# A change to a kernel

A Trainium2 kernel in raw Bass. Each change is traced through the code before it is run; then its result is given, and at the end why.

## The inputs

From the reference program:

~~~python
D_MODEL = 1024
BATCH = 1
SEQ = 256
DEPTH = 1
N_FOX_HEADS = 8
FOX_HEAD_DIM = 64
FOX_WIDTH = N_FOX_HEADS * FOX_HEAD_DIM
N_DIFF_HEADS = 4
DIFF_QK_DIM = 64
DIFF_V_DIM = 2 * DIFF_QK_DIM
DIFF_QK_WIDTH = N_DIFF_HEADS * 2 * DIFF_QK_DIM
DIFF_WIDTH = N_DIFF_HEADS * DIFF_V_DIM
MIX_WIDTH = FOX_WIDTH + DIFF_WIDTH
IN_SIZES = (FOX_WIDTH, FOX_WIDTH, FOX_WIDTH, N_FOX_HEADS,
            DIFF_QK_WIDTH, DIFF_QK_WIDTH, DIFF_WIDTH)
IN_WIDTH = sum(IN_SIZES)
IN_SPLITS = tuple(int(v) for v in np.cumsum(IN_SIZES)[:-1])
ROPE_THETA = 500000.0
ROPE_DIM = DIFF_QK_DIM // 4
D_FF = 2816
FFN_RESIDUAL_WEIGHT = 0.5
Q_BLOCK = 128
RMS_EPS = 1e-6
HG_HEADS = 8
HG_DK = 128
HG_DV = 128
HG_WIDTH = HG_HEADS * HG_DK
HG_CHUNK = 64
AT_HEADS = 8
AT_DH = 128
AT_WIDTH = AT_HEADS * AT_DH
MOBA_BLOCK = 256
MOBA_TOPK = 3
Q_CHUNK = 16
REL_BUCKETS = 32
REL_MAX_DIST = 128
D_FF_2 = -(-8 * D_MODEL // (3 * 256)) * 256
N_BRANCH = 2
NORM_EPS = 1e-6
IN_COLS = sum(IN_SIZES_2)
def setup_inputs(seed=0):
    out = dict(first_inputs(seed))
    for name, value in second_inputs(seed + 1).items():
        if name != "x":
            out[name + "_2"] = value
    return out
def setup_inputs(seed=0):
    import zlib
    import numpy as np
    out = dict(_drawn_inputs(seed))
    spreads = {}
    factors = {'ffn1_post_g': 3.858,
     'mix_post_g': 3.547,
     'fox_forget_b': 8.0,
     'diff_lambda_q1': 8.0,
     'diff_subln_g': 4.626,
     'ffn2_pre_g': 5.476,
     'ffn2_post_g': 7.928,
     'attn_norm_g_2': 5.625,
     'hg_out_norm_g_2': 8.0,
     'q_norm_g_2': 8.0,
     'k_norm_g_2': 8.0,
     'rel_bias_table_2': 5.003,
     'ffn_norm_g_2': 5.363}
    for name, (base, spread) in spreads.items():
        noise = np.random.default_rng([zlib.crc32(name.encode()), seed]).standard_normal(out[name].shape)
        drawn = base * np.exp(spread * noise) if base else spread * noise
        out[name] = __import__('jax').numpy.asarray(drawn.astype(out[name].dtype))
    for name, factor in factors.items():
        out[name] = (out[name] * factor).astype(out[name].dtype)
    return out
~~~

## The kernel

This version passes the check below. Parts that the changes do not touch are left out, as marked.

~~~python
from contextlib import ExitStack
import numpy as np
import concourse.bass as bass
from concourse import mybir
F32 = mybir.dt.float32
F32R = mybir.dt.float32r
BF16 = mybir.dt.bfloat16
U8 = mybir.dt.uint8
ALU = mybir.AluOpType
ACT = mybir.ActivationFunctionType
AX = mybir.AxisListType.X
P = 128
S = 256
TT = S // P
D = 1024
# ... lines 16 to 19 left out
BLK = 512
RING = 3
PIECE = 2048
# ... lines 23 to 31 left out
TOEP = 384
AUG = 64 + 2
FQ, FK, FV, DQ, DK, DV, MIX = 0, 8 * AUG, 16 * AUG, 16 * AUG + 512, 16 * AUG + 1024, 16 * AUG + 1536, 16 * AUG + 2048
HQ, HF, HI, HG, AQ, AK, AV, G0, G1 = (1024 * n for n in range(9))
PROJ = 9 * 1024
# ... lines 37 to 51 left out
FILLS = [DIFF_FIRST if u == T_WOUT else BY_HALF if u in (T_FFN1, T_WOUT2) else BY_TILE for u in range(9)]
C_ID, C_TRI, C_ONES, C_MASK, C_COS, C_SIN = 0, 128, 256, 384, 512, 528
C_END = 544
HG_FIRST, HG_LEAD, MOBA_FIRST = 24, 2, 54
MOBA_Q_SQUARES = [46, 47]
WIN_GROUPS = [1, 0]
DIFF_FROM, DIFF_LEAD, DIFF_BEHIND = 12, (4, 2), (5, 2, 2)
FOX_LEAD = (3, 3)
FOX_BEHIND = {4: (1, 2), 5: (1, 1), 6: (1, 1), 7: (1, 0)}
BY_B, BY_J = [(0, 0), (0, 1), (1, 0), (1, 1)], [(0, 0), (1, 0), (0, 1), (1, 1)]
LEVELS = [1, 2, 4, 8, 16, 32, 64]
R_LAM, R_FB, R_END = 0, 256, 264
G_TURN, G_QG, G_KG, G_GAM, G_END = 0, 72, 73, 74, 90
def constants():
    c = np.zeros((P, C_END), np.float32)
    row, col = np.arange(P)[:, None], np.arange(P)[None, :]
    c[:, C_ID:C_ID + P] = row == col
    c[:, C_TRI:C_TRI + P] = row <= col
    c[:, C_ONES:C_ONES + P] = 1.0
    c[:, C_MASK:C_MASK + P] = np.where(col > row, MASKED, 0.0)
    inv = np.float32(ROPE_THETA) ** (-np.arange(0, 16, 2, dtype=np.float32) / np.float32(16))
    ang = np.arange(S, dtype=np.float32)[:, None] * inv[None, :].astype(np.float32)
# ... lines 74 to 82 stand in the diff
    large = exact + (np.log(nf / exact) / np.log(REL_MAX_DIST / exact) * (REL_BUCKETS - exact)).astype(np.int32)
    bucket = np.where(dist < exact, dist, np.minimum(large, REL_BUCKETS - 1))
    hot = (np.arange(REL_BUCKETS)[:, None] == bucket[None, :]).astype(np.float32)
    return c, lv, hot
def per(ap, m):
    n = ap.shape[1]
    return ap.rearrange("p (k o) -> p k o", o=1).to_broadcast([ap.shape[0], n, m])
def build(nc, x_d, wg_d, wu_d, wd_d, win_d, wout_d, win2_d, whg_d, wat_d, wout2_d,
          fixed_d, rows_d, post_d, rel_d, level_d, hot_d, out_d, row_d, skew_d):
    with ExitStack() as ctx:
        def sb(name, shape, dt=F32):
            return ctx.enter_context(nc.sbuf_tensor(name, shape, dt))
        def sem(name):
            return ctx.enter_context(nc.semaphore(name))
        x = sb("x", [P, TT, D])
        raw = sb("raw", [P, RING, PIECE])
        whi = sb("whi", [P, RING, PIECE], F32R)
        wlo = sb("wlo", [P, RING, PIECE], F32R)
        act_hi = sb("act_hi", [P, KT, S], F32R)
        act_lo = sb("act_lo", [P, KT, S], F32R)
# ... lines 103 to 109 stand in the diff
        mask16 = sb("mask16", [P, P], BF16)
        xs = sb("xs", [P, TT, D])
        tmp = sb("tmp", [P, 2, BLK])
        junk = sb("junk", [P, D], BF16)
        post = sb("post", [P, D])
        with nc.sbuf_tensor("proj_rounded", [P, TT, PROJ], F32R) as proj_rounded:
            pass
        proj = sb("proj", [P, TT, PROJ])
        fgw = sb("fgw", [P, KT, 8])
        fgw_hi = sb("fgw_hi", [P, KT, 8], F32R)
        fgw_lo = sb("fgw_lo", [P, KT, 8], F32R)
        lf = sb("lf", [P, 5, TT, 8])
        lb = sb("lb", [P, 8, 8])
        lam = sb("lam", [P, 8])
        sums = sb("sums", [P, 62])
        post_ms = sb("post_ms", [P, TT])
        ms = sb("ms", [P, 32])
        rstd = sb("rstd", [P, 60])
        mhalf = sb("mhalf", [P, 32])
        warm = sb("warm", [P, 5])
        mx = sb("mx", [P, 8])
        nmx = sb("nmx", [P, 8])
        den = sb("den", [P, 4])
        rden = sb("rden", [P, 12])
# ... lines 134 to 140 stand in the diff
        e_sb = sb("att_e", [P, 2, 3 * P])
        pT_sb = sb("att_pT", [P, 2, 3 * P])
        dec_sb = sb("att_dec", [P, 2, 3 * P])
        qd_sb = dec_sb[:, :, :].rearrange("p a n -> p (a n)")[:, 0:2 * S].rearrange("p (a n) -> p a n", a=2)
        acc = ctx.enter_context(nc.psum_tensor("acc", [P, TT, 2, BLK], F32))
        gu = ctx.enter_context(nc.psum_tensor("gu", [P, TT, BLK], F32))
        tp = ctx.enter_context(nc.psum_tensor("tp", [P, 2, BLK], F32))
        def block_banks(g):
            b = g - 6
            if b < 6:
                return [gu, acc[:, 0, :, :], acc[:, 1, :, :], acc[:, 0, :, :], tp, acc[:, 0, :, :]][g] if b < 0 else \
# ... lines 152 to 157 stand in the diff
        tri = cst[:, C_TRI:C_TRI + P]
        ones = cst[:, C_ONES:C_ONES + P]
        x_in = [sem(f"x_in{i}") for i in range(2 * TT)]
        part_in = [sem(f"part_in{i}") for i in range(4)]
        part_hi, part_lo, warm_ready, fixed_in = sem("part_hi"), sem("part_lo"), sem("warm_ready"), sem("fixed_in")
        head_in, bias_parts_in, tail_in = sem("head_in"), sem("bias_parts_in"), sem("tail_in")
        raw_in = [sem(f"raw_in{s}") for s in range(RING)]
        hi_ready, lo_ready, piece_used = sem("hi_ready"), sem("lo_ready"), sem("piece_used")
        row_product, row_copied, row_padded = sem("row_product"), sem("row_copied"), sem("row_padded")
        row_out, rows_spread, bias_in, post_in = sem("row_out"), sem("rows_spread"), sem("bias_in"), sem("post_in")
        dve_setup, act_setup = sem("dve_setup"), sem("act_setup")
        src_ready, turn_full, turn_scaled = sem("src_ready"), sem("turn_full"), sem("turn_scaled")
        act_hi_ready, act_lo_ready = sem("act_hi_ready"), sem("act_lo_ready")
        row_sums, head_squares, head_sums = sem("row_sums"), sem("head_squares"), sem("head_sums")
        rstd_ready, pool_step, dve_step = sem("rstd_ready"), sem("pool_step"), sem("dve_step")
        post_gained = sem("post_gained")
        sil_ready, h_ready, hT_full = sem("sil_ready"), sem("h_ready"), sem("hT_full")
        hT_hi_ready, hT_lo_ready = sem("hT_hi_ready"), sem("hT_lo_ready")
        acc_bank, gu_first, x_half, post_mean = sem("acc_bank"), sem("gu_first"), sem("x_half"), sem("post_mean")
        evac_a, evac_d = sem("evac_a"), sem("evac_d")
        gate_rows, gate_copied = sem("gate_rows"), sem("gate_copied")
        gate_product, gate_abs, gate_log = sem("gate_product"), sem("gate_abs"), sem("gate_log")
# ... lines 180 to 189 left out
        hg_q, hg_k, hg_tot, hg_prod, hg_copied = (
            sem("hg_q"), sem("hg_k"), sem("hg_tot"), sem("hg_prod"), sem("hg_copied"))
# ... lines 192 to 215 left out
        turned = acc[:, 1, :, :]
# ... lines 217 to 228 left out
        def wout_banks(b):
            return (acc[:, 0, :, :], tp)[b]
        def total(m, t, b):
            return wout_banks(b)[:, t, :] if m == 1 else acc[:, t, b, :]
# ... lines 233 to 246 left out
        def win_place(b, t):
            if b < 3:
                return proj[:, t, DQ + b * BLK:DQ + (b + 1) * BLK]
            if b < 5:
                return heads(proj[:, t, (b - 3) * 8 * AUG:(b - 2) * 8 * AUG], 8)[:, :, 0:64]
            return proj[:, t, FV:FV + BLK]
        def fill_bank(u, i):
            if u == T_WOUT:
                return (gu if i < 2 else acc[:, 1, :, :])[:, i % 2, :]
            return {T_FFN2: acc[:, 1, :, :], T_WHG: acc[:, 1, :, :], T_WAT: gu, T_WOUT2: gu}.get(u, tp)[:, i % 2, :]
        def turned_place(u, t, h):
            if u in (T_WHG, T_WOUT2):
                return [heads(proj_rounded[:, t, col + h * BLK:col + (h + 1) * BLK], 4) for col in (HF, HG)]
# ... lines 260 to 267 left out
        for name in ("pre0", "post0", "pre1", "diff", "post1", "pre2", "post2", "pre3", "moba_q", "moba_k", "hg",
# ... lines 269 to 273 left out
            else:
                norms += [(name, t, 10 + 8 * t, 8, 1 / 128) if name == "hg" else
                          (name, t, t + (POST if name[:4] == "post" else 0), 1, 1 / D) for t in range(TT)]
        def norm_n(name, t=0):
            return [(m, a) for m, a, *_ in norms].index((name, t)) + 1
        def row_n(name, t, b=0):
            order = [("pre0", 0, 0), ("pre0", 1, 0)]
            for m in range(4):
                if m < 3:
                    order += [(f"post{m}", a, c) for a in range(TT) for c in range(2)]
# ... lines 284 to 296 left out
        def tot_of(n, t):
# ... lines 298 to 302 left out
            return post[:, t * 512 + at:t * 512 + at + (1024 >> n)]
        @block.sync
        def _(sp):
            def load(k, r, parts):
                if k >= RING:
                    sp.wait_ge(lo_ready, k - RING + 1 + 3 * r)
                for dst, src in parts:
                    sp.dma_start(dst, src).then_inc(raw_in[k % RING], 16)
            def gate_up(f, k, r, c, j):
                dst = raw[:, k % RING, :].rearrange("p (k n) -> p k n", k=4)
                load(k, r, [(dst[:, :, w * FC:(w + 1) * FC],
                             m.rearrange("(k p) n -> p k n", p=P)[:, 4 * j:4 * j + 4, bass.ds(c * FC, FC)])
                            for w, m in enumerate((wg_d[f], wu_d[f]))])
            def down(f, k, r, c):
                dst = raw[:, k % RING, :].rearrange("p (k n) -> p k n", k=2)
                load(k, r, [(dst[:, w, :], wd_d[f][bass.ds(c * FC + w * P, P), :]) for w in range(2)])
# ... lines 319 to 321 left out
            def half_piece(j, a):
                dst = raw[:, j, :].rearrange("p (k n) -> p k n", k=4)
                for w, m in enumerate((wg_d[0], wu_d[0])):
                    sp.dma_start(dst[:, 2 * a:2 * a + 2, w * FC:(w + 1) * FC],
# ... lines 326 to 352 left out
            def wide(w, k, r, col, j):
                dst = raw[:, k % RING, :].rearrange("p (k n) -> p k n", k=4)
                src = w.rearrange("(k p) n -> p k n", p=P)
                load(k, r, [(dst[:, 2 * a:2 * a + 2, :], src[:, 4 * j + 2 * a:4 * j + 2 * a + 2, bass.ds(col, BLK)])
# ... lines 357 to 364 left out
            def post_gain(m):
# ... lines 366 to 369 left out
                sp.dma_start(post[:, :], post_d[m:m + 1, :].to_broadcast([P, D])).then_inc(post_in, 16)
# ... lines 371 to 393 left out
        def _(pe):
# ... lines 395 to 424 left out
            def fill(u, i, src):
# ... lines 426 to 429 left out
                for a in range(4):
                    mm = pe.transpose(fill_bank(u, i)[:, a * P:(a + 1) * P], src(t, 4 * h + a), idn)
                mm.then_inc(turn_full, 1)
            def fills(u, src, *which):
                for i in which:
                    fill(u, i, src)
# ... lines 436 to 442 left out
            def warm_up(n):
                for _ in range(n):
                    pe.matmul(acc[:, 1, 1, :], junk[:, 0:P], junk[:, 0:BLK], start=True, stop=True)
# ... lines 446 to 502 left out
            def from_proj(col):
                return lambda t, k: proj[:, t, col + k * P:col + (k + 1) * P]
            def ffn(f, n0, u_next):
# ... lines 506 to 515 left out
                def down(k, r, hT, first, t):
# ... lines 517 to 519 left out
                    for a in range(2):
                        for b in range(2):
                            mm = three(acc[:, t, b, :], *hT(a, t), w_hi[:, a, b * BLK:(b + 1) * BLK],
# ... lines 523 to 525 left out
                def last_down(k, t):
# ... lines 527 to 529 left out
                    for b in range(2):
                        for a in range(2):
                            mm = three(acc[:, t, b, :], *of_last(a, t), w_hi[:, a, b * BLK:(b + 1) * BLK],
# ... lines 533 to 574 left out
            def turn_qk(p):
                kind, i = pair(p)
                for n in range(2):
                    for h in range(1 if kind == 1 else 2):
                        for t in range(TT):
                            if kind == 0:
                                src = proj[:, t, ((FQ, FK)[n] + (2 * i + h) * AUG):((FQ, FK)[n] + (2 * i + h + 1) * AUG)]
                            else:
                                col = (DQ, DK)[n] + i * P if kind == 1 else (AQ, AK)[n] + i * S + h * P
                                src = proj[:, t, col:col + P]
                            mm = pe.transpose(turned[0:src.shape[1], n, h * S + t * P:h * S + (t + 1) * P], src, idn)
# ... lines 586 to 614 left out
            def values(p):
# ... lines 616 to 618 left out
                for h in range(2):
                    wid = 64 if kind == 0 else P
                    col = (FV + i * P + 64 * h, DV + i * P, AV + i * S + h * P)[kind]
                    v = [proj[:, t, col:col + wid] for t in range(TT)]
# ... lines 623 to 676 left out
                        turn_qk(p + 2)
                    values(p)
                    products(FOX_BEHIND[p][1])
            def q_at(t, h):
                return proj[:, t, HQ + h * P:HQ + (h + 1) * P]
            def k_at(t, h):
                return proj[:, t, HF + h * P:HF + (h + 1) * P]
            def hg_turn(t):
                if t:
                    pe.wait_ge(hg_sig, t)
                    pe.wait_ge(hg_q0, t)
                for n, col in enumerate((HF, HQ)):
                    for h in range(8):
                        mm = pe.transpose(acc[:, n, h // 4, h % 4 * P:(h % 4 + 1) * P],
                                          proj[:, t, col + h * P:col + (h + 1) * P], idn)
                    mm.then_inc(hg_turned, 1)
            def hg_level(n, t):
                if n == 0:
                    pe.wait_ge(hg_q0, TT)
                    pe.wait_ge(hg_k, t + 1)
                else:
# ... lines 698 to 710 stand in the diff
                pe.wait_ge(hg_q, TT * n + 1)
                pe.wait_ge(hg_k, TT * n + 1)
                pe.wait_ge(hg_copied, TT * n + 1)
                for h in range(8):
                    mm = pe.matmul(acc[:, 0, h // 4, h % 4 * P:(h % 4 + 1) * P], k_at(0, h), q_at(1, h),
                                   start=True, stop=True)
                mm.then_inc(hg_prod, 1)
            def hg_values(t):
                pe.wait_ge(hg_copied, TT * len(LEVELS) + t + 1)
                pe.wait_ge(hg_cross, 1)
                for h in range(8):
# ... lines 722 to 729 stand in the diff
                block_half(n0, g0, h0)
                for p in range(p0, p0 + 4):
                    here = laid(p, 2 * h0)
                    scores(p)
                    quarters(n0, g0, here[0])
                    turn_weights(p)
                    quarters(n0, g0, here[1])
                    weights_read(p)
                    if p < p0 + 3:
                        turn_qk(p + 1)
                    values(p)
                    quarters(n0, g0, here[2])
            first_block()
            pe.wait_ge(bias_parts_in, 16 * 2)
            pe.matmul(acc[0:8, 0, 0, 0:S], rel[:, :], hot[:, :], start=True, stop=True).then_inc(row_product, 1)
            ffn(0, N_FFN1, T_WIN)
            start_block(T_WIN, N_WIN, block_banks(0))
            pe.wait_ge(dve_setup, 1)
            for f in range(KT):
                hi, lo = act_hi[:, f, :], act_lo[:, f, :]
                pe.matmul(tp[0:8, 0, 0:S], fgw_hi[:, f, :], hi, start=f == 0, stop=False)
# ... lines 751 to 801 left out
            for n in range(len(LEVELS) + 1):
# ... lines 803 to 823 left out
            for t in range(TT):
                if t:
                    filled(T_WHG, 4)
                for j in range(2):
                    half(N_WHG + j, 0, acc[:, :, 0, :], j, t, T_WHG)
            for j in range(2):
                for t in range(TT):
                    half(N_WHG + 2 + j, 0, acc[:, :, 1, :], j, t, T_WHG)
# ... lines 832 to 850 left out
            for b in range(2):
                for t in range(TT):
                    half(N_WOUT2 + b, 0, acc[:, :, b, :], 0, t, T_WOUT2)
# ... lines 854 to 857 left out
            for b in range(2):
                half(N_WOUT2 + 2 + b, 0, acc[:, :, b, :], 1, 0, T_WOUT2).then_inc(acc_bank, 1)
            half(N_WOUT2 + 2, 0, acc[:, :, 0, :], 1, 1, T_WOUT2)
            half(N_WOUT2 + 3, 0, acc[:, :, 1, :], 1, 1, T_WOUT2, tiles=[0])
            turn_x_half(T_FFN3, 0)
            half(N_WOUT2 + 3, 0, acc[:, :, 1, :], 1, 1, T_WOUT2, tiles=[1])
            turn_x_half(T_FFN3, 1)
            half(N_WOUT2 + 3, 0, acc[:, :, 1, :], 1, 1, T_WOUT2, tiles=[2, 3])
# ... lines 866 to 868 left out
        def _(act):
            def hi(k, r=0):
# ... lines 871 to 875 left out
                act.activation(split_weights(k)[0], raw[:, k % RING, :], ACT.Copy).then_inc(hi_ready, 1)
            def fills(u, *which):
                if u in TURN_AFTER:
                    act.wait_ge(piece_used, TURN_AFTER[u])
                for i in which:
                    f = turn_n(u) + i
                    act.wait_ge(turn_scaled, f + 1)
                    act.activation(turned_place(u, *FILLS[u][i])[0], heads(tmp[:, f % 2, :], 4), ACT.Copy)\
# ... lines 884 to 893 left out
            def acc_sums(m, t, b):
                await_bank(act, m, t, b)
                act.wait_ge(row_sums, row_n(f"post{m}", t, b) - 1)
# ... lines 897 to 919 left out
            def ffn(f, n0, n1):
# ... lines 921 to 935 left out
                def hidden(k, r, c):
# ... lines 937 to 939 left out
                    act.activation(hT_hi[:, :, :], tp[:, 0, :].rearrange("p (a n) -> p a n", a=2), ACT.Copy)\
# ... lines 941 to 970 left out
                for t in range(TT):
                    act.wait_ge(hT_full, h1 + NC + t)
                    act.activation(last_hT(act_hi, t), heads(tp[:, t, :], 2)[:, :, t * P:(t + 1) * P], ACT.Copy)\
                       .then_inc(hT_hi_ready, 1)
            def evac(g, used, dst):
                act.wait_ge(piece_used, used)
                src = block_banks(g)[:, 0, :]
                act.activation(dst, heads(src, 8) if len(dst.shape) == 3 else src, ACT.Copy, scale=rstd[:, 0:1])\
# ... lines 979 to 990 left out
            def q_out(p):
                kind = pair(p)[0]
                act.wait_ge(qkT_full, p + 1)
                if kind == 1:
                    act.activation(qd_sb[0:64, 0, :], turned[0:64, 0, 0:S], ACT.Copy, scale=FOX_SCALE)
                    act.activation(qd_sb[64:P, 1, :], turned[64:P, 0, 0:S], ACT.Copy, scale=FOX_SCALE).then_inc(qT_ready, 1)
                else:
                    r = AUG if kind == 0 else P
                    act.activation(q_sb[0:r, :, :], heads(turned[0:r, 0, :], 2), ACT.Copy,
                                   scale=FOX_SCALE if kind == 0 else cols[:, G_QG:G_QG + 1]).then_inc(qT_ready, 1)
            def exps(p):
# ... lines 1002 to 1005 left out
                src = logits(p)
                for h in range(2):
                    lt = late(p)[:, h * S:(h + 1) * S] if p < 8 else src[:, h, 0:S]
                    el = early(p)[:, h * P:(h + 1) * P] if p < 8 else src[:, h, S:3 * P]
# ... lines 1010 to 1014 left out
            def weights_out(p):
# ... lines 1016 to 1018 left out
                act.activation(pT_sb[:, 0, :], turned[:, 0, 0:3 * P], ACT.Copy).then_inc(pT_a, 1)
            def diff_and_fox():
                def squares(i):
                    act.wait_ge(o_out, i + 1)
                    for t in range(TT):
                        src = proj[:, t, MIX + BLK + i * P:MIX + BLK + (i + 1) * P]
                        n = 2 * i + t
                        ins = act.activation(junk[:, n * P:(n + 1) * P], src, ACT.Square, accum_out=sums[:, 2 + n:3 + n])
                    ins.then_inc(head_sums, 1)
# ... lines 1028 to 1090 left out
            def first_hi(j, a, n):
                cut = slice(a * BLK, (a + n) * BLK)
                act.wait_ge(part_in[2 * j + a // 2], 32)
                act.activation(split_weights(j)[0][:, cut], raw[:, j, cut], ACT.Copy)\
                   .then_inc(hi_ready if a + n == 4 else part_hi, 1)
            def first_setup():
                act.wait_ge(row_product, 1)
                act.activation(proj[0:8, 0, 0:S], acc[0:8, 0, 0, 0:S], ACT.Copy).then_inc(row_copied, 1)
# ... lines 1099 to 1101 left out
                act.wait_ge(tail_in, 16 * 3)
                act.activation(fgw_hi[:, :, :], fgw[:, :, :], ACT.Copy).then_inc(act_setup, 1)
# ... lines 1104 to 1119 left out
            act.dma_start(skew_d.rearrange("(p h n) -> p h n", p=P, h=8),
                          row_d.rearrange("(o h) n -> o h n", o=1).to_broadcast([P, 8, TOEP])).then_inc(rows_spread, 16)
# ... lines 1122 to 1151 left out
            for t in range(TT):
                z, q = (acc[:, n, :, :].rearrange("p b n -> p (b n)") for n in range(2))
                act.wait_ge(hg_turned, 2 * t + 1)
                act.activation(xs[:, t, :], z, ACT.Sigmoid)
                act.activation(proj[:, t, HF:HF + D], z, ACT.Sigmoid, scale=-1.0).then_inc(hg_sig, 1)
                act.wait_ge(hg_turned, 2 * t + 2)
                act.activation(proj[:, t, HQ:HQ + D], q, ACT.Copy, scale=HG_SCALE).then_inc(hg_q0, 1)
                after(N_WIN2, 6, HG_FIRST + 1 + 4 * t)
                if t == 0:
                    after(N_WIN2, 6, HG_FIRST + 3)
            after(N_WIN2, 6, HG_FIRST + 7)
            h = HG_FIRST + 8
            n = TT * (len(LEVELS) + 1)
            for _ in range(n):
                after(N_WIN2, 6, h)
                if h in MOBA_Q_SQUARES:
                    t = MOBA_Q_SQUARES.index(h)
                    act.wait_ge(hg_k, 2 * TT)
                    act.wait_ge(hg_tot, 2 * TT)
                    act.wait_ge(evac_a, 16)
                    act.wait_ge(evac_d, 16)
                    act.activation(xs[:, t, :], proj[:, t, AQ:AQ + D], ACT.Square).then_inc(head_squares, 1)
                h += 1
# ... lines 1175 to 1181 stand in the diff
                act.activation(xs[:, t, :], proj[:, t, AK:AK + D], ACT.Square).then_inc(head_squares, 1)
            after(N_WIN2, 6, h)
            for t in range(TT):
                act.wait_ge(hg_o, t + 1)
                act.wait_ge(head_sums, head_n("moba_k", t))
                act.activation(xs[:, t, :], acc[:, t, :, :].rearrange("p b n -> p (b n)"), ACT.Square)\
                   .then_inc(head_squares, 1)
                after(N_WIN2, 6, h + 1 + t)
            for t in range(TT):
                after(N_WIN2, 6, h + 3 + t)
                act.activation(proj[:, t, HF:HF + D], proj[:, t, HG:HG + D], ACT.Sigmoid).then_inc(hg_gate, 1)
            load_table(2, ACT.Exp)
            for h in range(h + 5, MOBA_FIRST - 1):
                after(N_WIN2, 6, h)
            left = attention_between(8, N_WIN2, 6, MOBA_FIRST)
            for h in left:
                next_hi(N_WIN2, 6, h)
            fills(T_WHG, 0, 1)
            fills(T_WHG, 2, 3)
            after(N_WIN2, 6, 71)
            act.wait_ge(evac_d, 24)
# ... lines 1203 to 1221 left out
        def _(pool):
            steps = [0]
            def link(ins):
                steps[0] += 1
                ins.then_inc(pool_step, 1)
                pool.wait_ge(pool_step, steps[0])
            def norm(name, tile=None):
                for m, t, col, n, inv in norms:
                    if m != name or tile not in (None, t):
                        continue
                    if name[:2] == "po":
                        pool.wait_ge(post_mean, TT * int(name[4:]) + t + 1)
                        pool.tensor_tensor(rstd[:, col:col + 1], post_ms[:, t:t + 1], mhalf[:, 0:1], ALU.pow)\
                            .then_inc(rstd_ready, 1)
                        continue
                    if name[:2] == "pr":
                        pool.wait_ge(row_sums, row_n(name, t))
                    else:
                        pool.wait_ge(head_sums, head_n(name, t))
                    link(pool.tensor_scalar(ms[:, 0:n], sums[:, col:col + n], inv, EPS, ALU.mult, ALU.add))
                    pool.tensor_tensor(rstd[:, col:col + n], ms[:, 0:n], mhalf[:, 0:n], ALU.pow).then_inc(rstd_ready, 1)
                    pool.wait_ge(rstd_ready, norm_n(name, t))
            def norms_between(m):
                if m < 3:
                    norm(f"post{m}")
                norm(f"pre{m + 1}")
            link(pool.memset(mhalf[:, :], -0.5))
            pool.wait_ge(part_in[3], 32)
            for dst, src in ((hot[:, :], hot_d), (rel[:, :], rel_d)):
                pool.dma_start(dst, src).then_inc(bias_parts_in, 16)
            with nc.allow_non_contiguous_dma(reason="eight columns"):
# ... lines 1253 to 1259 stand in the diff
            pool.wait_ge(evac_d, 2)
            for t in range(TT):
                qk = proj[:, t, DQ:DQ + D].rearrange("p (g n) -> p g n", g=16)
                x1, x2 = qk[:, :, 0:8], qk[:, :, 8:16]
                c, s = (cst[:, C + 8 * t:C + 8 * t + 8].rearrange("p (o n) -> p o n", o=1).to_broadcast([P, 16, 8])
                        for C in (C_COS, C_SIN))
                part = [xs[:, 0, BLK + n * P:BLK + (n + 1) * P].rearrange("p (g n) -> p g n", g=16) for n in range(4)]
                pool.tensor_tensor(part[0], x1, c, ALU.mult)
                pool.tensor_tensor(part[1], x2, s, ALU.mult)
                pool.tensor_tensor(part[2], x2, c, ALU.mult)
                link(pool.tensor_tensor(part[3], x1, s, ALU.mult))
                pool.tensor_tensor(x1, part[0], part[1], ALU.subtract)
                link(pool.tensor_tensor(x2, part[2], part[3], ALU.add))
            pool.nop().then_inc(roped, 1)
            norm("diff")
            norms_between(1)
            norms_between(2)
            for n in range(2, len(LEVELS) + 2):
                m = 2 ** (n - 2)
                for t in range(TT if n <= len(LEVELS) else 1):
                    pool.wait_ge(hg_tot, TT * (n - 2) + t + 1)
                    pool.wait_ge(hg_prod, TT * (n - 1) + t + 1)
                    k = proj[:, t, HF:HF + D].rearrange("p (b two m) -> p b two m", two=2, m=m)[:, :, 0, :]
                    tot = tot_of(n - 2, t).rearrange("p (b two) -> p b two", two=2)[:, :, 1:2]
                    pool.tensor_tensor(k, k, tot.to_broadcast([P, D // (2 * m), m]), ALU.mult).then_inc(hg_k, 1)
            norm("moba_q")
            norm("moba_k")
            for t in range(TT):
                v = heads(proj[:, t, AK:AK + D], 8)
                ins = pool.tensor_tensor(v, v, per(rstd[:, 42 + 8 * t:50 + 8 * t], P), ALU.mult)
            ins.then_inc(moba_normed, 1)
            pool.wait_ge(hg_o, TT)
            pool.wait_ge(rows_spread, 16)
            for t in range(TT):
                pool.dma_start(heads(proj[:, t, HI:HI + D], 8),
# ... lines 1295 to 1299 left out
        def _(dve):
            steps = [0]
            def link(ins):
                steps[0] += 1
                ins.then_inc(dve_step, 1)
# ... lines 1305 to 1309 left out
            def half_lo(k, b):
                dve.wait_ge(hi_ready, k + 1)
                w_hi, w_lo = (w[:, b * PIECE // 2:(b + 1) * PIECE // 2] for w in split_weights(k))
                ins = dve.tensor_tensor(w_lo, raw[:, k % RING, b * PIECE // 2:(b + 1) * PIECE // 2], w_hi.bitcast(F32),
                                        ALU.subtract)
                if b:
                    ins.then_inc(lo_ready, 1)
            def fill_scaled(u, i):
# ... lines 1318 to 1322 left out
                dve.tensor_tensor(heads(tmp[:, f % 2, :], 4), heads(fill_bank(u, i), 4),
                                  per(cols[:, at:at + 4], P), ALU.mult).then_inc(turn_scaled, 1)
            def fill_rest(u, i):
# ... lines 1326 to 1328 left out
                dve.tensor_tensor(rest, heads(tmp[:, f % 2, :], 4), hi.bitcast(F32), ALU.subtract)\
# ... lines 1330 to 1342 left out
            def gained(m, t, b):
                if t == 0 and b == 0:
                    dve.wait_ge(post_in, 16 * (m + 1))
                dve.wait_ge(row_sums, row_n(f"post{m}", t, b))
                dve.scalar_tensor_tensor(out=columns(xs, t, b), in0=total(m, t, b), scalar=32.0 if m == 1 else 16.0,
                                         in1=post[:, b * BLK:(b + 1) * BLK], op0=ALU.mult, op1=ALU.mult)\
                   .then_inc(post_gained, 1)
            def mean(m, t):
                at = POST + 2 * t
                dve.wait_ge(row_sums, row_n(f"post{m}", t, 1))
                dve.scalar_tensor_tensor(out=post_ms[:, t:t + 1], in0=sums[:, at:at + 1], scalar=EPS * D,
                                         in1=sums[:, at + 1:at + 2], op0=ALU.add, op1=ALU.add).then_inc(post_mean, 1)
            def postnorm(m, t):
                mean(m, t)
                gained(m, t, 1)
                dve.wait_ge(rstd_ready, norm_n(f"post{m}", t))
# ... lines 1359 to 1363 left out
            def residual(j, t, b):
                await_bank(dve, j, t, b)
                dve.tensor_tensor(columns(x, t, b), columns(x, t, b), acc[:, t, b, :], ALU.add).then_inc(x_half, 1)
# ... lines 1367 to 1387 left out
            def ffn(f, n0, n1):
# ... lines 1389 to 1420 left out
                for t in range(TT):
                    dve.wait_ge(hT_hi_ready, h1 + NC + t)
                    dve.tensor_tensor(last_hT(act_lo, t), heads(tp[:, t, :], 2)[:, :, t * P:(t + 1) * P],
                                      last_hT(act_hi, t).bitcast(F32), ALU.subtract).then_inc(hT_lo_ready, 1)
            def evac(g, used, dst):
                dve.wait_ge(piece_used, used)
                src = block_banks(g)[:, 1, :]
                dve.tensor_scalar(dst, heads(src, 8) if len(dst.shape) == 3 else src, rstd[:, 1:2], None, ALU.mult)\
# ... lines 1429 to 1441 left out
            def k_out(p):
# ... lines 1443 to 1446 left out
                elif kind == 0:
                    dve.tensor_copy(k_sb[0:AUG, :, :], heads(turned[0:AUG, 1, :], 2)).then_inc(kT_ready, 1)
                else:
                    dve.tensor_scalar(k_sb[:, :, :], heads(turned[:, 1, :], 2), cols[:, G_KG:G_KG + 1], None, ALU.mult)\
                       .then_inc(kT_ready, 1)
            def late_maxima(p):
                dve.wait_ge(scores_done, p + 1)
                n = 4 * (p % 2)
                dve.tensor_reduce(mx[:, n:n + 2], heads(late(p), 2), AX, ALU.max)
            def maxima(p, late_found=False):
                dve.wait_ge(scores_done, p + 1)
                lt, el = heads(late(p), 2), heads(early(p), 2)
                if p >= 8:
                    if p >= 10:
                        dve.wait_ge(exp_done, p - 1)
                    i, dst = p - 8, logits(p)
                    b = [heads(proj[:, t, HI + i * S:HI + (i + 1) * S], 2) for t in range(TT)]
                    for t in range(TT):
                        dve.scalar_tensor_tensor(out=dst[:, :, t * P:(t + 1) * P], in0=lt[:, :, t * P:(t + 1) * P],
                                                 scalar=MOBA_SCALE, in1=b[t], op0=ALU.mult, op1=ALU.add)
                    dve.scalar_tensor_tensor(out=dst[:, :, S:3 * P], in0=el, scalar=MOBA_SCALE, in1=b[1],
                                             op0=ALU.mult, op1=ALU.add).then_inc(logits_ready, 1)
                    dve.wait_ge(logits_ready, i + 1)
                    lt, el = dst[:, :, 0:S], dst[:, :, S:3 * P]
# ... lines 1471 to 1490 left out
            def output(p):
# ... lines 1492 to 1495 left out
                if kind == 1:
                    dve.wait_ge(lam_scaled, i + 1)
                    for t in range(TT):
                        r = n + 4 + (0 if t else 1)
                        ins = dve.tensor_scalar(tmp[:, 0, t * P:(t + 1) * P], o[1][t], rden[:, r:r + 1], None, ALU.mult)
                    ins.then_inc(other_scaled, 1)
                    dve.wait_ge(other_scaled, i + 1)
                for t in range(TT):
                    for h in range(1 if kind == 1 else 2):
                        r = rden[:, n + (0 if t else 2) + h:n + (0 if t else 2) + h + 1]
                        col = (MIX + i * P + 64 * h, MIX + BLK + i * P, AQ + i * S + h * P)[kind]
                        if kind == 1:
                            ins = dve.scalar_tensor_tensor(out=proj[:, t, col:col + P], in0=o[0][t], scalar=r,
                                                           in1=tmp[:, 0, t * P:(t + 1) * P], op0=ALU.mult, op1=ALU.subtract)
                        else:
                            wid = 64 if kind == 0 else P
                            ins = dve.tensor_scalar(proj[:, t, col:col + wid], o[h][t], r, None, ALU.mult)
                ins.then_inc(o_out, 1)
            def diff_and_fox():
                def normed(i):
                    dve.wait_ge(rstd_ready, norm_n("diff", i))
                    for t in range(TT):
                        d = proj[:, t, MIX + BLK + i * P:MIX + BLK + (i + 1) * P]
                        ins = dve.tensor_scalar(d, d, rstd[:, 2 + 2 * i + t:3 + 2 * i + t], None, ALU.mult)
                        if i == 3:
                            ins.then_inc(src_ready, 1)
# ... lines 1522 to 1590 left out
                        block_out(n0, g0, h)
                    if p < p0 + 3:
                        k_out(p + 1)
                    output(p)
                    if p < p0 + 3 and put_off:
                        next_lo(n0, g0, put_off.pop(0))
                    for h in here[2]:
                        block_out(n0, g0, h)
                        put_off.append(h)
                also(p0 + 3)
                return put_off
            def first_lo(j, a, n):
                cut = slice(a * BLK, (a + n) * BLK)
                if a + n == 4:
                    dve.wait_ge(hi_ready, j + 1)
                else:
                    dve.wait_ge(part_hi, a + 1 if j == 0 else 4)
                w_hi, w_lo = split_weights(j)
                dve.tensor_tensor(w_lo[:, cut], raw[:, j, cut], w_hi[:, cut].bitcast(F32), ALU.subtract)\
                   .then_inc(lo_ready if a + n == 4 else part_lo, 1)
            def first_setup():
                dve.wait_ge(tail_in, 16 * 3)
# ... lines 1613 to 1619 stand in the diff
                g = cols[:, G_TURN + 8 * T_WOUT + 4:G_TURN + 8 * T_WOUT + 8]
                link(dve.tensor_scalar(g, g, 1.0 - LAM_INIT, None, ALU.mult))
            dve.memset(junk[:, 0:BLK], 0.0).then_inc(warm_ready, 1)
            dve.memset(proj[0:8, 0, S:TOEP], MASKED).then_inc(row_padded, 1)
            dve.wait_ge(head_in, 16)
            fill_scaled(T_FFN1, 0)
            first_lo(0, 0, 1)
            fill_rest(T_FFN1, 0)
            first_lo(0, 1, 1)
            fill_scaled(T_FFN1, 1)
            first_lo(0, 2, 1)
            first_lo(0, 3, 1)
            fill_rest(T_FFN1, 1)
            fill_scaled(T_FFN1, 2)
            first_lo(1, 0, 2)
            fill_rest(T_FFN1, 2)
            fill_scaled(T_FFN1, 3)
            first_lo(1, 2, 2)
            fill_rest(T_FFN1, 3)
            lo(2)
            ffn(0, N_FFN1, N_WIN)
            norms_between(0, T_WIN, N_WIN)
# ... lines 1642 to 1651 left out
            for n in range(2):
                q1, k1 = (rows[:, R_LAM + (2 * n + a) * 64:R_LAM + (2 * n + a + 1) * 64] for a in range(2))
                ins = dve.tensor_tensor_reduce(tmp[:, 0, n * 64:(n + 1) * 64], q1, k1, 1.0, 0.0, ALU.mult, ALU.add,
                                               lam[:, n:n + 1])
            ins.then_inc(lam_in, 1)
            dve.wait_ge(gate_product, 1)
            for t in range(TT):
                ins = dve.scalar_tensor_tensor(out=lf[:, 0, t, :], in0=tp[:, 0, 8 * t:8 * t + 8], scalar=rstd[:, t:t + 1],
                                               in1=rows[:, R_FB:R_FB + 8], op0=ALU.mult, op1=ALU.add)
            link(ins)
# ... lines 1662 to 1699 left out
            for t in range(TT):
                dve.wait_ge(hg_sig, t + 1)
                f, k = heads(xs[:, t, :], 8), heads(proj[:, t, HF:HF + D], 8)
# ... lines 1703 to 1707 left out
                after(N_WIN2, 6, HG_FIRST + 1 + 4 * t)
                if t == 0:
                    after(N_WIN2, 6, HG_FIRST + 3)
            after(N_WIN2, 6, HG_FIRST + 7)
            h = HG_FIRST + 8
            def decay_q(n, t):
                dve.wait_ge(hg_prod, TT * (n - 1) + t + 1)
                q = proj[:, t, HQ:HQ + D]
                if n == 1:
                    dve.wait_ge(hg_q0, TT)
                    dve.tensor_tensor(q, q, xs[:, t, :], ALU.mult).then_inc(hg_q, 1)
                    return
                m = 2 ** (n - 2)
                right = q.rearrange("p (b two m) -> p b two m", two=2, m=m)[:, :, 1, :]
                tot = tot_of(n - 2, t).rearrange("p (b two) -> p b two", two=2)
                dve.wait_ge(hg_q, TT * (n - 2) + t + 1)
                dve.tensor_tensor(right, right, tot[:, :, 0:1].to_broadcast([P, D // (2 * m), m]), ALU.mult)\
                   .then_inc(hg_q, 1)
                if n <= len(LEVELS):
                    nxt = tot_of(n - 1, t).rearrange("p (b o) -> p b o", o=1)
                    dve.tensor_tensor(nxt, tot[:, :, 0:1], tot[:, :, 1:2], ALU.mult).then_inc(hg_tot, 1)
# ... lines 1729 to 1742 stand in the diff
                at = {"moba_q": 26, "moba_k": 42, "hg": 10}[name] + 8 * t
                dve.tensor_reduce(sums[:, at:at + 8], heads(xs[:, t, :], 8), AX, ALU.add).then_inc(head_sums, 1)
            for n in range(len(LEVELS) + 1):
                for t in range(TT):
                    if n < len(LEVELS) or t:
                        decay_q(n + 1, t)
                    diag(n, t)
                    after(N_WIN2, 6, h)
                    if h in MOBA_Q_SQUARES:
                        square_sums("moba_q", MOBA_Q_SQUARES.index(h))
                    h += 1
            for t in range(TT):
                square_sums("moba_k", t)
            after(N_WIN2, 6, h)
            for t in range(TT):
                dve.wait_ge(rstd_ready, norm_n("moba_q", t))
                v = heads(proj[:, t, AQ:AQ + D], 8)
                ins = dve.tensor_tensor(v, v, per(rstd[:, 26 + 8 * t:34 + 8 * t], P), ALU.mult)
                if t:
                    ins.then_inc(moba_normed, 1)
                square_sums("hg", t)
                after(N_WIN2, 6, h + 1 + t)
            for t in range(TT):
                dve.wait_ge(rstd_ready, norm_n("hg", t))
                dve.tensor_tensor(heads(proj[:, t, HQ:HQ + D], 8), heads(acc[:, t, :, :].rearrange("p b n -> p (b n)"), 8),
# ... lines 1768 to 1787 left out
            def merge_hg(b):
                dve.wait_ge(piece_used, N_WHG + 2 + 2 * b)
                dve.wait_ge(merge_gates, TT)
                for t in range(TT):
                    total, gate = (proj[:, t, col + b * BLK:col + (b + 1) * BLK] for col in (HI, G0))
                    dve.tensor_tensor(total, acc[:, t, b, :], gate, ALU.mult).then_inc(merged, 1)
# ... lines 1794 to 1821 left out
def kernel(**inputs):
    import concourse.bacc as bacc
    from concourse.bass_utils import run_bass_kernel_spmd
    def of(name, *shape):
        return np.ascontiguousarray(np.asarray(inputs[name]).reshape(shape))
    const, lv, hot_np = constants()
    one = np.ones((P, 8), np.float32)
    def by_feature(name):
        return of(name, KT, P).T
    def of_head(name, times):
        return np.repeat(of(name, P, 1), times, axis=1)
    packed_cols = np.concatenate([
# ... lines 1834 to 1838 left out
    packed_rows = np.concatenate([
# ... lines 1840 to 1853 left out
    arrays["fixed"] = np.concatenate([packed_cols, const], axis=1)
    arrays["packed_rows"] = np.ascontiguousarray(packed_rows)
    arrays["post_gains"] = np.concatenate([of(n, 1, D) for n in ("ffn1_post_g", "mix_post_g", "ffn2_post_g")], axis=0)
    arrays["rel_table"] = of("rel_bias_table_2", REL_BUCKETS, 8)
    arrays["level_masks"] = lv.reshape(P, -1)
# ... lines 1859 to 1863 left out
    row = nc.dram_tensor("bias_rows", (8, TOEP), F32, kind="Internal").ap()
    build(nc, d["x"], [d[f"gate{f}"] for f in range(3)], [d[f"up{f}"] for f in range(3)],
          [d[f"down{f}"] for f in range(3)], d["w_in"], d["w_out"], d["w_in_2"], d["w_branch_hg_2"],
          d["w_branch_attn_2"], d["w_out_2"], d["fixed"], d["packed_rows"], d["post_gains"], d["rel_table"],
          d["level_masks"], d["one_hot"], out, row, skew)
    r = run_bass_kernel_spmd(nc, [{"in_" + n: a for n, a in arrays.items()}], core_ids=[0])
    return r.results[0]["out"].reshape(1, S, D)
~~~

## The check

Each version is built for the chip and then run in the instruction-level simulator with its race detector on. The run must end, and the outputs must be finite and agree with the reference within bounds. A version can fail by a data race, a semaphore race, a deadlock, NaN or inf, wrong values, a read of memory that it has not written, or a refusal by the build. The simulator fills memory that was never written with NaN and refuses most reads of bytes that still belong to an earlier tile.

## Change 1, to the kernel above

~~~diff
--- before.py
+++ after.py
@@ -74,9 +74,10 @@
     for t in range(TT):
         c[:, C_COS + 8 * t:C_COS + 8 * t + 8] = np.cos(ang[t * P:(t + 1) * P])
         c[:, C_SIN + 8 * t:C_SIN + 8 * t + 8] = np.sin(ang[t * P:(t + 1) * P])
-    lv = np.zeros((P, len(LEVELS), P), np.float32)
+    lv = np.zeros((P, len(LEVELS), P // 2), np.float32)
     for n, m in enumerate(LEVELS):
-        lv[:, n, :] = (row // (2 * m) == col // (2 * m)) & (row // m % 2 == 0) & (col // m % 2 == 1)
+        right = np.arange(P)[np.arange(P) // m % 2 == 1][None, :]
+        lv[:, n, :] = (row // (2 * m) == right // (2 * m)) & (row // m % 2 == 0)
     dist = 255 - np.arange(S)
     exact = REL_BUCKETS // 2
     nf = np.maximum(dist, 1).astype(np.float32)
@@ -103,7 +104,7 @@
         rows = sb("rows", [P, R_END])
         fixed = sb("fixed", [P, C_END + G_END])
         cols, cst = fixed[:, 0:G_END], fixed[:, G_END:G_END + C_END]
-        level = sb("level", [P, len(LEVELS), P], U8)
+        level = sb("level", [P, len(LEVELS), P // 2], U8)
         hot = sb("hot", [REL_BUCKETS, S])
         rel = sb("rel", [REL_BUCKETS, 8])
         id16 = sb("id16", [P, P], BF16)
@@ -134,7 +135,7 @@
         with ExitStack() as ffn_part:
             sil, hid = (ffn_part.enter_context(nc.sbuf_tensor(n, [P, TT, FC], F32)) for n in ("sil", "hid"))
             hT_hi, hT_lo = (ffn_part.enter_context(nc.sbuf_tensor(n, [P, 2, S], F32R)) for n in ("hT_hi", "hT_lo"))
-        with nc.sbuf_tensor("hg_attn", [P, 8, 3, P], F32) as attnT:
+        with nc.sbuf_tensor("hg_attn", [P, 3, 8, P], F32) as attnT:
             pass
         q_sb = sb("att_q", [P, 2, S])
         k_sb = sb("att_k", [P, 2, S])
@@ -152,6 +153,8 @@
                     [gu, acc[:, 0, :, :], acc[:, 1, :, :]][b % 3]
             return [gu, tp][b % 2] if b < 14 else [acc[:, 0, :, :], tp][b % 2]
         FORMER = {3: 1, 5: 3, 9: 6, 10: 7, 11: 8, 12: 9, 14: 12, 15: 13, 16: 14, 17: 15, 18: 16, 19: 17, 21: 19, 22: 20, 23: 21}
+        def right_of(ap, m):
+            return ap.rearrange("p (b two m) -> p b two m", two=2, m=m)[:, :, 1, :]
         def heads(ap, n):
             return ap.rearrange("p (h n) -> p h n", h=n)
         idn = cst[:, C_ID:C_ID + P]
@@ -698,13 +701,16 @@
                     pe.wait_ge(hg_q, TT * (n - 1) + t + 1)
                     if n > 1:
                         pe.wait_ge(hg_k, TT * (n - 1) + t + 1)
-                    pe.wait_ge(hg_copied, TT * (n - 1) + t + 1)
+                    pe.wait_ge(hg_copied, TT * max(n - 2, 0) + t + 1)
                 for h in range(8):
-                    out = acc[:, t, h // 4, h % 4 * P:(h % 4 + 1) * P]
-                    if n == len(LEVELS):
-                        mm = pe.matmul(out[0:64, 64:P], k_at(t, h)[:, 0:64], q_at(t, h)[:, 64:P], start=True, stop=True)
+                    if n == 0:
+                        mm = pe.matmul(acc[:, t, h // 4, h % 4 * P:(h % 4 + 1) * P], k_at(t, h), q_at(t, h),
+                                       start=True, stop=True)
                     else:
-                        mm = pe.matmul(out, k_at(t, h), q_at(t, h), start=True, stop=True)
+                        m = LEVELS[n - 1]
+                        keys = 64 if m == 64 else P
+                        out = acc[0:keys, t, n % 2, h * 64:(h + 1) * 64].rearrange("p (b m) -> p b m", m=m)
+                        mm = pe.matmul(out, k_at(t, h)[:, 0:keys], right_of(q_at(t, h), m), start=True, stop=True)
                 mm.then_inc(hg_prod, 1)
             def hg_across():
                 n = len(LEVELS)
@@ -722,8 +728,8 @@
                     v = [proj[:, a, HI + h * P:HI + (h + 1) * P] for a in range(TT)]
                     o = acc[:, t, h // 4, h % 4 * P:(h % 4 + 1) * P]
                     if t:
-                        pe.matmul(o, attnT[:, h, 1, :], v[0], start=True, stop=False)
-                    mm = pe.matmul(o, attnT[:, h, 2 if t else 0, :], v[t], start=not t, stop=True)
+                        pe.matmul(o, attnT[:, 1, h, :], v[0], start=True, stop=False)
+                    mm = pe.matmul(o, attnT[:, 2 if t else 0, h, :], v[t], start=not t, stop=True)
                 mm.then_inc(hg_o, 1)
             def attention_between(p0, n0, g0, h0):
                 turn_qk(p0)
@@ -1175,7 +1181,7 @@
             act.wait_ge(evac_a, 18)
             act.wait_ge(evac_d, 18)
             act.wait_ge(hg_prod, n + 1)
-            act.activation(attnT[:, :, 1, :], heads(acc[:, 0, :, :].rearrange("p b n -> p (b n)"), 8), ACT.Copy)\
+            act.activation(attnT[:, 1, :, :], heads(acc[:, 0, :, :].rearrange("p b n -> p (b n)"), 8), ACT.Copy)\
                .then_inc(hg_cross, 1)
             for t in range(TT):
                 act.wait_ge(head_sums, head_n("moba_q", t))
@@ -1253,7 +1259,7 @@
                 pool.dma_start(fgw[:, :, :], win_d.rearrange("(k p) n -> p k n", p=P)[:, :, FOX_GATE:FOX_GATE + 8])\
                     .then_inc(tail_in, 16)
             pool.dma_start(rows[:, :], rows_d.to_broadcast([P, R_END])).then_inc(tail_in, 16)
-            pool.dma_start(post[:, 0:len(LEVELS) * P], level_d).then_inc(tail_in, 16)
+            pool.dma_start(post[:, 0:len(LEVELS) * P // 2], level_d).then_inc(tail_in, 16)
             norm("pre0")
             norms_between(0)
             pool.wait_ge(evac_a, 2)
@@ -1613,7 +1619,7 @@
                 dve.wait_ge(fixed_in, 16)
                 dve.tensor_copy(id16[:, :], idn)
                 dve.tensor_copy(mask16[:, :], cst[:, C_MASK:C_MASK + P])
-                dve.tensor_copy(level[:, :, :].rearrange("p l n -> p (l n)"), post[:, 0:len(LEVELS) * P])
+                dve.tensor_copy(level[:, :, :].rearrange("p l n -> p (l n)"), post[:, 0:len(LEVELS) * P // 2])
                 dve.wait_ge(act_setup, 1)
                 dve.tensor_tensor(fgw_lo[:, :, :], fgw[:, :, :], fgw_hi[:, :, :].bitcast(F32), ALU.subtract)\
                    .then_inc(dve_setup, 1)
@@ -1729,14 +1735,19 @@
                     dve.wait_ge(hg_tot, TT * (n - 1) + t + 1)
             def diag(n, t):
                 dve.wait_ge(hg_prod, TT * n + t + 1)
-                src = heads(acc[:, t, :, :].rearrange("p b n -> p (b n)"), 8)
-                dst = attnT[:, :, 2 * t, :]
+                src = heads(acc[:, t, :, :].rearrange("p b n -> p (b n)"), 8) if n == 0 else \
+                    heads(acc[:, t, n % 2, :], 8)
+                dst = attnT[:, 2 * t, :, :]
                 if n == 0:
                     ins = dve.tensor_tensor(dst, src, idn.rearrange("p (o n) -> p o n", o=1).to_broadcast([P, 8, P]), ALU.mult)
                 elif n == len(LEVELS):
-                    ins = dve.tensor_copy(dst[0:64, :, 64:P], src[0:64, :, 64:P])
+                    dve.wait_ge(hg_copied, TT * (n - 1) + t + 1)
+                    ins = dve.tensor_copy(dst[0:64, :, 64:P], src[0:64, :, :])
                 else:
-                    ins = dve.copy_predicated(dst, level[:, n - 1:n, :].to_broadcast([P, 8, P]), src)
+                    m = LEVELS[n - 1]
+                    to = right_of(dst.rearrange("p h n -> p (h n)"), m)
+                    mask = level[:, n - 1:n, :].to_broadcast([P, 8, 64])
+                    ins = dve.copy_predicated(to, mask, src)
                 ins.then_inc(hg_copied, 1)
             def square_sums(name, t):
                 dve.wait_ge(head_squares, head_n(name, t) - head_n("diff", 3))
~~~

### Trace

1. Hunks, in order.
- `constants`: `lv` goes from [128, 7, 128] to [128, 7, 64], keeping only the right-hand columns of each level.
- `level`: the U8 tile goes from 896 to 448 bytes per partition.
- `hg_attn`: [P, 8, 3, P] becomes [P, 3, 8, P], with slot first and head second.
- `right_of`: a new view helper.
- `hg_level`: the `hg_copied` wait falls from level n-1 to level max(n-2, 0). Levels n >= 1 write 64 columns per head into bank `acc[:, t, n % 2]`.
- `hg_values` and the ACT cross copy use the new `attnT` index order.
- The Pool DMA and the DVE cast of the masks use `len(LEVELS) * P // 2` columns.
- `diag`: new source, destination and mask views, plus a wait on `hg_copied` at the last level.

2. Mask contents. For m=1, `right` is 1,3,...,127. For m=4 it is 4..7,12..15,... For m=64 it is 64..127. Each has 64 entries in increasing order. `right_of` splits columns as (b, two, m) and takes two=1, so its order is b then m, the same list. The row condition is unchanged, and the column condition holds by construction. `lv.reshape(P, -1)` has 7*64 = 448 columns. `len(LEVELS) * P // 2` is 896//2 = 448 in both the DMA and the cast, so every byte of `level` is written before `dve_setup`.

3. Product shapes. At n=1, m=1, the moving operand is [128, 64, 1] with step 2. The output is `acc[0:128, t, 1, h*64:(h+1)*64]` viewed as [128, 64, 1]. At n=4, m=8, both are [128, 8, 8]. At n=7, m=64, `keys` is 64, the moving operand is [128, 1, 64] and the output is [64, 1, 64]. Eight heads fill 8*64 = 512 fp32, exactly one 2 KiB bank, so no matmul crosses a bank. Every matmul is `start=True, stop=True`. A later head clears the written-bits of the bank but not the data (the Trainium skill, PSUM page), and nothing accumulates there.

4. Does the looser PE wait let a product overwrite a bank still being read? `diag(n, t)` makes `hg_copied` TT*n+t+1.
- n=1: waits for t+1, so `diag(0, t)` has finished with both banks. It writes bank 1.
- n=2: waits for t+1 again and writes bank 0, last read by `diag(0, t)`. `diag(1, t)` may be reading bank 1.
- n=3: waits for 2+t+1, so `diag(1, t)` is complete. It writes bank 1.
- n=7: waits for 10+t+1, so `diag(5, t)`, the last reader of bank 1, is complete.
PE and DVE are therefore always in different banks of the same t. This also meets the PSUM page's warning that two engines in the same bank and quadrant at the same time collide. The two values of t use different banks throughout.

5. Do q and k still hold the right level when read? Product n waits for `hg_q` TT*(n-1)+t+1 and, from n=2, for the same value of `hg_k`. `decay_q(n+1, t)` waits for `hg_prod` TT*n+t+1 before changing q. Pool at level n+1 waits for that `hg_prod` too. Neither chain passed through `hg_copied`. The `tot` buffers are partly in left-out lines, but Pool's read for level n-1 finishes before product n-1, and `decay_q(n, t)` waits for that product. Closed.

6. Consecutive `diag` writes to one `attnT` slot were formerly ordered through PE's wait on `hg_copied`. That route is gone for n >= 2. What orders `diag(2, 0)` after `diag(1, 0)`, whose column patterns overlap? DVE issues diag(1,0), decay_q(2,1), diag(1,1), decay_q(3,0), diag(2,0). For n from 2 to 7, `decay_q(n, t)` issues the `nxt` multiply with `.then_inc(hg_tot, 1)` and then runs `dve.wait_ge(hg_tot, TT * (n - 1) + t + 1)`. In `decay_q(3, 0)` this waits for 5, raised by an instruction issued after diag(1,0). The skill calls the Vector queue strict FIFO, and its VectorE page says the next op does not start until the pipe empties; the completion of `nxt` therefore covers diag(1,0). The same holds for diag(6,t), through `decay_q(7, t)` waiting for 12+t+1.

7. At n=7, `decay_q(8, t)` has no `nxt`, and for t=0 it is not called at all. Here the new line `dve.wait_ge(hg_copied, TT * (n - 1) + t + 1)` asks for 13 or 14, raised by diag(6,0) or diag(6,1), both already issued. It orders the overlapping plain copy and cannot deadlock. For n=1, PE waited for diag(0,t). All levels are covered.

8. `hg_across` waits for `hg_copied` 15, which is diag(7,0), before using both banks of `acc[:, 0]`. `hg_values(t)` waits for 14+t+1 and for `hg_cross`. The increment total remains 16, all from DVE in one order, so no wait can be met by a different set.

9. `diag` shapes. At n=0 source and destination are [128, 8, 128] and the whole slot is written, zeros off the diagonal included, so later predicated writes leave no unwritten bytes. At n=7 `dst[0:64, :, 64:P]` and `src[0:64, :, :]` are both [64, 8, 64]. For n=1..6, `to` is [128, 512/m, m] while mask and source are [128, 8, 64]. Element counts are 512 each. In flat order, element h*64 + b*m + i means head h, block b, offset i in all three, since `dst` is contiguous over (h, n) in the new layout. Might the builder or simulator demand equal shapes? An instruction streams elements by step and count, which fits unequal groupings. The Trainium skill does not say whether this call checks shapes; a residual risk remains.

10. Operand legality: one PSUM tensor input with the rest in SBUF, fp32 destination, U8 mask as before. The innermost steps are element-aligned, and `to` needs only two free dimensions.

11. Reuse of the `hg_attn` bytes. Its size is still 12288 bytes. Slot 0 now covers bytes 0..4095, over `q_sb` and `k_sb`. Earlier attention reads on PE precede product 0, which diag(0,t) waits for. Later `q_out(8)` waits for `qkT_full`, raised by PE after the `hg_values` matmuls, which complete in program order. The cross copy fills slot 1 of all heads, and `hg_values` reads `[:, 1, h, :]`, `[:, 0, h, :]` and `[:, 2, h, :]`, matching the writers.

12. No fault follows from the printed lines. The riskiest new access is the predicated write of level n over level n-1, closed by the `hg_tot` wait in `decay_q` and, at the last level, by the added `hg_copied` wait. The bank alternation closes by `TT * max(n - 2, 0) + t + 1`. What remains is a possible shape check on `copy_predicated`. The forecast is a pass.

Verdict before the run: it passes the check (chance of passing: 83 in 100).

### Result

The version passed the check. It also gave the right result on a Trainium2 chip.

## Why change 1 passed

A near version failed with a data race:

~~~text
RaceCondition: Single-core race (core 0)
WRITE(hg_attn) without proper synchronization with prior op WRITE(hg_attn) which is DVE instruction #435, but this WRITE is only synchronized with DVE instructions through #434.
Prior Instruction I-6026 : DVE CopyPredicated wait:S[hg_prod]>=14 out=[dt.float32@hg_attn_set+2080:[[3072, 128], [64, 16], [1, 32]]] in=[dt.uint8@level_set+320:[[448, 128], [0, 8], [1, 64]], dt.float32@acc_set+1024:[[2048, 128], [1, 512]]]  update:S[hg_copied]++1
Current Instruction I-6037 : DVE TensorCopy wait:S[hg_prod]>=16 out=[dt.float32@hg_attn_set+2112:[[3072, 64], [128, 8], [1, 64]]] in=[dt.float32@acc_set+1536:[[2048, 64], [1, 512]]]  update:S[hg_copied]++1
~~~

From that version to this one:

~~~diff
--- before.py
+++ after.py
@@ -1742,4 +1742,5 @@
                     ins = dve.tensor_tensor(dst, src, idn.rearrange("p (o n) -> p o n", o=1).to_broadcast([P, 8, P]), ALU.mult)
                 elif n == len(LEVELS):
+                    dve.wait_ge(hg_copied, TT * (n - 1) + t + 1)
                     ins = dve.tensor_copy(dst[0:64, :, 64:P], src[0:64, :, :])
                 else:
~~~

The weak spot is the order between successive DVE writes of one `attnT` slot. The earlier kernel made PE wait for `hg_copied` of level n-1 before product n, so `hg_prod` carried the order to `diag(n, t)`. The wait `TT * max(n - 2, 0) + t + 1` drops that route from n=2.

For levels n = 2 to 6, the `decay_q(n + 1, t)` issued just before `diag(n, t)` raises `hg_tot` after `diag(n - 1, t)` and then waits for it. At the last level, `decay_q` has no `nxt` and is not called for t=0. `diag(7, 0)` is still covered by `decay_q(7, 1)`, issued after `diag(6, 0)` and waiting for `hg_tot` 14. Nothing comparable follows `diag(6, 1)`.

The near version's message names exactly that pair. `hg_prod>=14` is `diag(6, 1)`, DVE #435, writing from 2048+32. `hg_prod>=16` is `diag(7, 1)`, writing from 2048+64. Their patterns share columns 96 to 127 on partitions 0 to 63. Order was known only through #434, likely the `nxt` multiply of `decay_q(7, 1)`.

The added `dve.wait_ge(hg_copied, TT * (n - 1) + t + 1)` asks for 14 there. The message gives the deciding rule: DVE issue order alone does not synchronize two overlapping writes. PSUM stays safe because a product and the `diag` that may still be reading use banks of opposite parity.

The trace in hindsight. The forecast was right. Steps 6 and 7 decided it: the `hg_tot` waits cover levels 2 to 6, and the new wait asks for 13 or 14 at the last level. Step 6 has one false support: "the next op does not start until the pipe empties". The VectorE page qualifies this with "A next op that is not held starts earlier". The message's counting through #434 supports the cover by a later completion instead. The pass settles the shape doubt of step 9 for build and simulator, and the correct chip run settles it there. Step 5 on the `tot` buffers and step 11 on `qkT_full` rested partly on left-out lines.

To carry over. When a cross-engine wait is loosened to overlap work, list the same-engine overlapping writes it also ordered (here VectorE's), and find for each pair a remaining semaphore wait or an explicit drain, down to the last level and each tile, where the helper chain may stop.
